# A change to a kernel

A Trainium2 kernel in raw Bass. Each change is traced through the code before it is run; then its result is given, and at the end why.

## The inputs

From the reference program:

~~~python
D_MODEL = 1024
BATCH = 1
SEQ = 256
DEPTH = 1
N_BRANCH = 4
BRANCH_W = D_MODEL // 4
HEAD_DIM = 64
POOL_WINDOWS = (2, 4, 8, 16)
POOL_GROUP = BRANCH_W // len(POOL_WINDOWS)
FOX_HEADS = BRANCH_W // HEAD_DIM
DSA_HEADS = BRANCH_W // HEAD_DIM
IDX_HEADS = 4
IDX_DIM = 64
DSA_TOPK = 256
CONV_W = 31
CONV_CH = BRANCH_W
N_GROUPS = 4
EXPERTS_PER_GROUP = 4
N_EXPERTS = N_GROUPS * EXPERTS_PER_GROUP
TOP_K_INNER = 2
D_FF_EXPERT = D_MODEL // 2
Q_BLOCK = 128
LN_EPS = 1e-5
NEG_INF = -1e30
DEEPNORM_ALPHA = (2.0 * DEPTH) ** 0.25
DEEPNORM_BETA = (8.0 * DEPTH) ** -0.25
SPLIT_SIZES = (
    BRANCH_W,
    FOX_HEADS * HEAD_DIM,
    FOX_HEADS * HEAD_DIM,
    FOX_HEADS * HEAD_DIM,
    FOX_HEADS,
    DSA_HEADS * HEAD_DIM,
    HEAD_DIM,
    HEAD_DIM,
    IDX_HEADS * IDX_DIM,
    IDX_DIM,
    IDX_HEADS,
    2 * CONV_CH,
    N_BRANCH * D_MODEL,
)
P_TOTAL = sum(SPLIT_SIZES)
kernel_name = "hybrid_pool_fox_dsa_conv_hmoe_deepnorm"
def setup_inputs(seed: int = 0) -> dict:
    key = jax.random.key(seed)
    ks = jax.random.split(key, 32)
    L, D = DEPTH, D_MODEL
    f32 = jnp.float32
    nrm = lambda k, shape, s: (jax.random.normal(k, shape, f32) * s)
    return {
        "x": nrm(ks[0], (BATCH, SEQ, D), 1.0),
        "ln_in_g": 1.0 + nrm(ks[1], (D,), 0.05),
        "ln_in_b": nrm(ks[2], (D,), 0.05),
        "w_in": nrm(ks[3], (L, D, P_TOTAL), D ** -0.5),
        "b_forget": 3.0 + nrm(ks[4], (L, FOX_HEADS), 0.5),
        "b_gate": nrm(ks[5], (L, N_BRANCH * D), 0.1),
        "pool_w": nrm(ks[6], (L, len(POOL_WINDOWS), POOL_GROUP, POOL_GROUP), POOL_GROUP ** -0.5),
        "pool_scale": 1.0 + nrm(ks[7], (L, BRANCH_W), 0.1),
        "conv_dw": nrm(ks[8], (L, CONV_W, CONV_CH), CONV_W ** -0.5),
        "conv_b": nrm(ks[9], (L, CONV_CH), 0.02),
        "conv_ln_g": 1.0 + nrm(ks[10], (L, CONV_CH), 0.05),
        "conv_ln_b": nrm(ks[11], (L, CONV_CH), 0.05),
        "w_branch": nrm(ks[12], (L, N_BRANCH, BRANCH_W, D), BRANCH_W ** -0.5),
        "w_out": nrm(ks[13], (L, D, D), D ** -0.5 * DEEPNORM_BETA),
        "ln1_g": 1.0 + nrm(ks[14], (L, D), 0.05),
        "ln1_b": nrm(ks[15], (L, D), 0.05),
        "router_g": nrm(ks[16], (L, D, N_GROUPS), D ** -0.5),
        "router_g_b": nrm(ks[17], (L, N_GROUPS), 0.01),
        "router_e": nrm(ks[18], (L, D, N_EXPERTS), D ** -0.5),
        "router_e_b": nrm(ks[19], (L, N_EXPERTS), 0.01),
        "expert_w_gate": nrm(ks[20], (L, N_EXPERTS, D, D_FF_EXPERT), D ** -0.5),
        "expert_w_up": nrm(ks[21], (L, N_EXPERTS, D, D_FF_EXPERT), D ** -0.5),
        "expert_w_down": nrm(ks[22], (L, N_EXPERTS, D_FF_EXPERT, D), D_FF_EXPERT ** -0.5 * DEEPNORM_BETA),
        "ln2_g": 1.0 + nrm(ks[23], (L, D), 0.05),
        "ln2_b": nrm(ks[24], (L, D), 0.05),
    }
def setup_inputs(seed=0):
    import zlib
    import numpy as np
    out = dict(_drawn_inputs(seed))
    spreads = {}
    factors = {'b_forget': 37.096,
     'b_gate': 3.403,
     'conv_b': 5.38,
     'conv_ln_g': 3.383,
     'conv_ln_b': 5.323,
     'router_g_b': 24.32,
     'router_e_b': 24.201}
    for name, (base, spread) in spreads.items():
        noise = np.random.default_rng([zlib.crc32(name.encode()), seed]).standard_normal(out[name].shape)
        drawn = base * np.exp(spread * noise) if base else spread * noise
        out[name] = __import__('jax').numpy.asarray(drawn.astype(out[name].dtype))
    for name, factor in factors.items():
        out[name] = (out[name] * factor).astype(out[name].dtype)
    return out
~~~

## The kernel

This version passes the check below. Parts that the changes do not touch are left out, as marked.

~~~python
import concourse.bass as bass
from concourse import mybir
from contextlib import ExitStack
def hybrid_trunk_kernel(nc: bass.Bass, a: dict, out: bass.AP):
    F32 = mybir.dt.float32
    I32 = mybir.dt.int32
    ALU = mybir.AluOpType
    ACT = mybir.ActivationFunctionType
    AX = mybir.AxisListType
    P = 128
    T, D = a["x"].shape[1], a["x"].shape[2]
    TB = T // P
    KC = D // P
    HALF = 512
# ... lines 15 to 22 left out
    NE = a["router_e"].shape[2]
    EPG = NE // NG
    DFF = a["expert_w_gate"].shape[3]
    FC = DFF // P
    PAIRS = NE // 2
    GROUPS = NE // 4
    BODY = 4
    CAP = 64
    PASSES = T // CAP
# ... lines 32 to 36 left out
    ALPHA = 2.0 ** 0.25
# ... lines 38 to 40 left out
    sizes = dict(pool=BW, fq=BW, fk=BW, fv=BW, ff=NH, dq=BW, dk=DH, dv=DH, iq=BW, ik=DH, iw=NH,
                 conv=2 * BW, gate=NB * D)
    col, at = {}, 0
    for name, n in sizes.items():
        col[name] = at
        at += n
    x_v = a["x"][0].rearrange("(t p) d -> p t d", p=P)
# ... lines 48 to 55 stand in the diff
    for name, src in (("ln_in_g", a["ln_in_g"].rearrange("(c p) -> c p", p=P)),
                      ("ln_in_b", a["ln_in_b"].rearrange("(c p) -> c p", p=P)),
                      ("conv_dw", a["conv_dw"][0].rearrange("w (c p) -> (w c) p", p=P)),
                      ("pool_scale", a["pool_scale"][0].rearrange("(c p) -> c p", p=P)),
# ... lines 60 to 70 left out
    with ctx:
        def sb(name, shape, dt=F32):
            return ctx.enter_context(nc.sbuf_tensor(name, shape, dt))
        def sem(name):
            return ctx.enter_context(nc.semaphore(name))
        SLOTS = 6
        RING = 8
# ... lines 78 to 80 left out
        ring = sb("ring", [P, RING, KC * HALF])
# ... lines 82 to 85 left out
        def early(part, shape, rows=P):
# ... lines 87 to 99 left out
        lnp = sb("lnp", [P, 2, D])
        hn = sb("hn", [P, TB, D])
        work = sb("work", [P, TB, D])
# ... lines 103 to 105 left out
        ident = sb("ident", [P, P])
# ... lines 107 to 150 left out
        lg = early(2, [TB, NG + NE])
        xg = early(2, [KC, 2 * P])
        rt = early(2, [16, TB, NE])
        rq = early(2, [5, TB * (NG + NE)])
        rv = early(2, [3, TB * (NG + 1)])
        rankp = early(2, [PASSES * GROUPS + 1, TB, 4])
        wpair = early(2, [PASSES * PAIRS + 1, TB, 2])
        wcur = early(2, [TB, 2])
        wslot = early(2, [1])
        silu_g = early(2, [DFF])
        assert place[2] <= KC * HALF
# ... lines 162 to 166 left out
        disp = moe_rounded(TB * 4 * CAP).rearrange("p (t e s) -> p t e s", t=TB, e=4)
        comb = moe_rounded(2 * TB * P).rearrange("p (i n) -> p i n", i=2)
        yhi = moe_rounded(D)
        ylo = moe_rounded(D)
# ... lines 171 to 178 stand in the diff
        bank = ctx.enter_context(nc.psum_tensor("bank", [P, 8, HALF], F32))
        def pair_bank(i):
            return bank[:, i:i + 2, :].rearrange("p a (j k) -> p (a j) k", j=2)
        s_x = [sem(f"x_loaded{t}") for t in range(TB)]
# ... lines 183 to 187 left out
        s_lnp = sem("ln_params_loaded")
# ... lines 189 to 220 left out
        s_idx = sem("indexer_scores_in_psum")
# ... lines 222 to 256 left out
        s_h1 = sem("layer1_output_ready")
        s_rtT = sem("router_logits_by_channel_in_psum")
# ... lines 259 to 264 left out
        s_tot = sem("expert_totals_in_psum")
        s_tab = sem("tables_ready")
        s_np = sem("passes_known")
        s_h1hi = sem("layer1_output_rounded")
        s_h1lo = sem("layer1_output_rest_rounded")
        m_zero = sem("first_merge_operands_cleared")
# ... lines 271 to 278 stand in the diff
        m_u = sem("expert_up_in_psum")
        m_silu = sem("expert_silu_done")
        m_h = sem("expert_hidden_ready")
        m_hT = sem("expert_hidden_turned")
# ... lines 283 to 288 stand in the diff
        m_ylo = sem("expert_output_rest_rounded")
        m_c = sem("combined_in_psum")
        m_acc = sem("residual_sum_begun_or_added_to")
        s_dch = sem("vector_chain")
# ... lines 293 to 300 left out
        FRONT = {"s_idx": (0, 2), "s_dsa": (1, 4), "s_fox": (2, 1), "s_val": (3, 2), "s_conv": (4, 1),
# ... lines 302 to 313 left out
        def loaded(eng, name):
            eng.wait_ge(s_slot[SLOT[name]], LOADED[name])
        def rounded_slot(s):
            return rounded[s][:, :].rearrange("p (k n) -> p k n", n=HALF)
# ... lines 318 to 325 left out
        QUARTER = KC * HALF // 4
# ... lines 327 to 330 left out
        USED = {"s_idx": (s_unit, 2), "s_dsa": (s_unit, 4), "s_fox": (s_unit, 6), "s_val": (s_unit, 8),
                "s_conv": (s_unit, 10)}
        USED.update({f"g{t}": (s_gate, 2 * t + 2) for t in range(8)})
        USED.update({f"wb{q}": (s_up, 8 * q + 8) for q in range(2)})
        def slot_free(eng, name):
# ... lines 336 to 348 stand in the diff
                eng.dma_start(expert_slot(s)[:, e], src[:, e]).then_inc(s_slot[s], 8 * 2)
        @block.sync
        def _(sp):
            for t in range(TB):
                sp.dma_start(work[:, t, :], x_v[:, t, :]).then_inc(s_x[t], 16)
            d = slot("s_idx", IDXC)
# ... lines 355 to 369 left out
            def load_bgate(t):
# ... lines 371 to 374 left out
                sp.dma_start(bgate[:, t % 2, :],
                             a["b_gate"][0][c:c + HALF].partition_broadcast(P)).then_inc(s_bg[t % 2], 16)
            for t in range(8):
# ... lines 378 to 380 left out
                sp.dma_start(slot(f"g{t}"), w_in[:, :, c:c + HALF]).then_inc(s_slot[SLOT[f"g{t}"]], 16)
# ... lines 382 to 404 left out
            def load_pairs(body, half, first):
                for n in range(first, BODY * 6):
                    pair, part = divmod(n, 6)
                    before, bpart = divmod(n - RING + BODY * 6, 6)
                    sp.wait_ge(PART_USED[bpart], body * BODY + before - BODY + 1)
# ... lines 410 to 412 left out
            sp.wait_ge(s_np, 1)
# ... lines 414 to 418 left out
            sp.wait_ge(s_h1, TB)
            sp.dma_start(ln1p[:, 0, :], a["ln2_g"][0].partition_broadcast(P)).then_inc(s_lnp, 16)
            sp.dma_start(ln1p[:, 1, :], a["ln2_b"][0].partition_broadcast(P)).then_inc(s_lnp, 16)
            sp.wait_ge(s_fin, 1)
            sp.dma_start(out_v[:, 0, :], work[:, 0, :]).then_inc(s_out, 16)
            sp.wait_ge(s_fin, 2)
            sp.dma_start(out_v[:, 1, 0:HALF], work[:, 1, 0:HALF]).then_inc(s_out, 16)
            sp.wait_ge(s_fin2, 1)
            sp.dma_start(out_v[:, 1, HALF:D], work[:, 1, HALF:D]).then_inc(s_out, 16)
            sp.wait_ge(s_out, 16 * 3)
        @block.gpsimd
        def _(pool):
            n = [0]
            def link(ins):
                n[0] += 1
                ins.then_inc(s_pch, 1)
                pool.wait_ge(s_pch, n[0])
# ... lines 436 to 457 left out
            def affine(t, dst, lnp, done):
                link(pool.tensor_tensor(dst[:, t, :], work[:, t, :], lnp[:, 0, :], ALU.mult))
                pool.tensor_tensor(dst[:, t, :], dst[:, t, :], lnp[:, 1, :], ALU.add).then_inc(done, 1)
# ... lines 461 to 463 left out
            pool.dma_start(rbias[:, 0:NG], a["router_g_b"][0].partition_broadcast(P)).then_inc(s_small, 16)
            pool.dma_start(rbias[:, NG:NG + NE], a["router_e_b"][0].partition_broadcast(P)).then_inc(s_small, 16)
# ... lines 466 to 468 left out
            pool.wait_ge(s_lnp, 32)
# ... lines 470 to 477 left out
            for name in ("s_val", "s_conv"):
                for q in range(4):
                    c = slice(q * QUARTER, (q + 1) * QUARTER)
                    pool.wait_ge(s_whi[name], q + 1)
                    pool.tensor_tensor(rounded[SLOT[name]][:, c], ring[:, SLOT[name], c],
                                       rounded[ROUNDED_AT[name]][:, c], ALU.subtract).then_inc(s_wlo[name], 1)
            def tile_rest(t):
                for q in range(4):
                    c = slice(q * QUARTER, (q + 1) * QUARTER)
                    pool.wait_ge(s_hi, 4 * t + q + 1)
                    pool.tensor_tensor(rounded[SLOT[f"g{t}"]][:, c], ring[:, SLOT[f"g{t}"], c],
                                       rounded[tile_part(t, 0)][:, c], ALU.subtract).then_inc(s_lo[1], 1)
            def gate_bias(t):
# ... lines 491 to 494 left out
                pool.tensor_tensor(g, g, bgate[:, t % 2, :].unsqueeze(1).broadcast_to([P, TB, HALF]),
                                   ALU.add).then_inc(s_gbias, 1)
# ... lines 497 to 500 left out
            for q in range(4):
                c = slice(q * QUARTER, (q + 1) * QUARTER)
                pool.wait_ge(s_wbhi, q + 1)
                pool.tensor_tensor(rounded[SLOT["wb1"]][:, c], ring[:, SLOT["wb1"], c],
                                   rounded[WB_PART[1][0]][:, c], ALU.subtract).then_inc(s_wblo[1], 1)
            for j in range(2):
                for q in range(4):
                    c = slice(q * QUARTER, (q + 1) * QUARTER)
                    pool.wait_ge(s_wohi, 4 * j + q + 1)
                    pool.tensor_tensor(rounded[SLOT[f"wo{j}"]][:, c], ring[:, SLOT[f"wo{j}"], c],
                                       rounded[WO_PART[j][0]][:, c], ALU.subtract).then_inc(s_wolo, 1)
            pool.wait_ge(s_mix, 4 * NB)
            pool.memset(comb[:, :, :].bitcast(F32), 0.0).then_inc(m_zero, 1)
            pool.memset(moe_r[:, moe_at[0] - 2 * D:moe_at[0]].bitcast(F32), 0.0).then_inc(m_ylo, 1)
            pool.wait_ge(s_lnp, 64)
# ... lines 516 to 525 stand in the diff
            link(pool.tensor_tensor(o, o, ln1p[:, 0, HALF:D], ALU.mult))
            pool.tensor_tensor(o, o, ln1p[:, 1, HALF:D], ALU.add).then_inc(s_fin2, 1)
        @block.scalar
        def _(act):
# ... lines 530 to 534 left out
            def turned_rows(t, turned, bk, gain, bias, done, k0=0):
                act.wait_ge(turned, t + 1)
                for k in range(k0, k0 + KC // 2):
                    c = k - k0
                    last = act.activation(hT[:, k, t * P:(t + 1) * P],
                                          bank[:, bk + 2 * t + k0 // (KC // 2), c * P:(c + 1) * P],
                                          ACT.Identity, bias=vcol[:, ROW[bias] + k:ROW[bias] + k + 1],
                                          scale=vcol[:, ROW[gain] + k:ROW[gain] + k + 1])
                last.then_inc(done, 1)
# ... lines 544 to 556 stand in the diff
                return bank[:, unit_bank[name], :].rearrange("p (c t) -> p c t", c=2)
            def relu(b):
                act.wait_ge(s_idx, b + 1)
# ... lines 560 to 564 left out
            act.activation(iqT[:, :, :], u, ACT.Copy).then_inc(s_uout["iq"], 1)
            u = unit("ikdk")
            for src, dst in ((slice(0, DH), ikT), (slice(DH, P), dkT)):
                for half in (slice(0, DH), slice(DH, P)):
                    last = act.activation(dst[half, :], u[src, 0, :], ACT.Copy)
# ... lines 570 to 572 left out
            act.activation(hT_part[0], hT[:, :, :], ACT.Copy).then_inc(s_hThi, 1)
            def unit_rounded(name, used=None):
                if used:
                    act.wait_ge(s_unit, used)
                loaded(act, name)
# ... lines 578 to 583 left out
            act.activation(misc[:, :, :], u[:, :, 0:DH + 2 * NH], ACT.Copy).then_inc(s_uout["misc"], 1)
            relu(0)
            act.wait_ge(s_ls, 1)
            act.activation(fs[:, 2], fs[:, 1], ACT.Exp, scale=-1.0).then_inc(s_lsa, 1)
            u = unit("dq")
            act.activation(dqT[:, :, :], u, ACT.Copy, scale=SCALE).then_inc(s_uout["dq"], 1)
# ... lines 590 to 604 left out
            act.activation(fqT[:, :, :], u, ACT.Copy, scale=SCALE).then_inc(s_uout["fq"], 1)
            u = unit("fk")
            act.activation(fkT[:, :, :], u, ACT.Copy).then_inc(s_uout["fk"], 1)
            unit_rounded("s_conv", 6)
            u = unit("fv")
            act.activation(fv[:, :, :], u, ACT.Copy).then_inc(s_uout["fv"], 1)
# ... lines 611 to 620 left out
            def turned(kc):
# ... lines 622 to 627 left out
                act.activation(probT[:, kc, :], bank[:, 6, :], ACT.Copy).then_inc(s_pTo, 1)
            def branch(i):
                act.wait_ge(s_pv, 2 * (i + 1))
                act.activation(brT[:, 1 + i], bank[:, 7, :].rearrange("p (j t) -> p j t", j=2),
                               ACT.Copy).then_inc(s_att, 1)
            def gate_out(t, b):
# ... lines 634 to 636 left out
                act.activation(g[:, b, nb, :], bank[:, b, :], ACT.Copy).then_inc(s_gout, 1)
# ... lines 638 to 640 left out
            act.activation(poolv[:, :, PADP:PADP + T], u, ACT.Copy).then_inc(s_uout["pool"], 1)
# ... lines 642 to 696 left out
            act.dma_start(ln1p[:, 0, :], a["ln1_g"][0].partition_broadcast(P)).then_inc(s_lnp, 16)
            act.dma_start(ln1p[:, 1, :], a["ln1_b"][0].partition_broadcast(P)).then_inc(s_lnp, 16)
            act.wait_ge(s_czT, 1)
            for c in range(2):
                last = act.activation(brT[:, 3, c, :], bank[:, 7, c * T:(c + 1) * T], ACT.Silu,
                                      bias=vcol[:, ROW["conv_ln_b"] + c:ROW["conv_ln_b"] + c + 1],
                                      scale=vcol[:, ROW["conv_ln_g"] + c:ROW["conv_ln_g"] + c + 1])
# ... lines 704 to 713 left out
            def merged_rounded(i):
                act.wait_ge(s_mT, i + 1)
                act.activation(merged_part[0][:, 2 * i:2 * i + 2, :],
                               bank[:, 4 + i % 2, :].rearrange("p (c t) -> p c t", c=2), ACT.Copy)\
                    .then_inc(s_mTo, 1)
            def w_out_rounded(j, quarters):
                loaded(act, f"wo{j}")
                for q in quarters:
                    c = slice(q * QUARTER, (q + 1) * QUARTER)
                    act.activation(rounded[WO_PART[j][0]][:, c], ring[:, SLOT[f"wo{j}"], c], ACT.Copy)\
# ... lines 724 to 734 left out
            turned_rows(0, s_zT, 4, "ln1_g", "ln1_b", s_h1Ta)
            root(1)
            turned_rows(0, s_zT, 4, "ln1_g", "ln1_b", s_h1Ta, KC // 2)
# ... lines 738 to 770 stand in the diff
            root(1)
            act.wait_ge(s_shift, 1)
            act.activation(work[:, 1, HALF:D], acc[:, 1, HALF:D], ACT.Identity, bias=mv[:, 1, 5:6],
                           scale=mv[:, 1, 4:5]).then_inc(s_zlast, 1)
        @block.tensor
        def _(pe):
            def stay_warm(bk, n):
                for _ in range(n):
                    pe.transpose(bank[:, bk, 0:P], ident[:, :], ident[:, :])
# ... lines 780 to 782 left out
            pe.transpose(bank[:, 4, 0:NIN], vrows[0:NIN, :], ident[0:NIN, 0:NIN]).then_inc(s_vT, 1)
            def turn_rows(ready, bk, done):
                for t in range(TB):
                    pe.wait_ge(ready, t + 1)
                    for k in range(KC):
                        c = k % (KC // 2)
                        last = pe.transpose(bank[:, bk + 2 * t + k // (KC // 2), c * P:(c + 1) * P],
                                            work[:, t, k * P:(k + 1) * P], ident[:, :])
# ... lines 791 to 871 left out
            pe.transpose(bank[:, 7, 0:NROW], vrows[:, :], ident[0:NROW, 0:NROW]).then_inc(s_vT, 1)
# ... lines 873 to 1052 left out
            for t in range(TB):
# ... lines 1054 to 1059 left out
                last.then_inc(s_rtT, 1)
            for t in range(TB):
                pe.wait_ge(s_rtTo, t + 1)
                last = pe.transpose(bank[:, 2, t * 32:t * 32 + NG + NE], lgT[0:NG + NE, t * P:(t + 1) * P],
                                    ident[0:NG + NE, 0:NG + NE])
# ... lines 1065 to 1068 left out
            o = bank[:, 1, 0:TB * NE]
            pe.matmul(o[:, 0:TB * NE], tri[:, P:2 * P], mask.rearrange("p t e -> p (t e)"),
                      start=True, stop=False)
            pe.matmul(o[:, NE:2 * NE], tri[:, 2 * P:3 * P], mask[:, 0, :], start=False, stop=True)\
                .then_inc(s_rank, 1)
            pe.matmul(bank[:, 7, 0:NE], tri[:, 2 * P:3 * P], mask[:, 0, :], start=True, stop=False)
            pe.matmul(bank[:, 7, 0:NE], tri[:, 2 * P:3 * P], mask[:, 1, :], start=False, stop=True)\
                .then_inc(s_tot, 1)
            def gather(b):
                for k in (2 * b, 2 * b + 1):
                    for t in range(TB):
                        for part in (h1hi, h1lo):
                            last = pe.matmul(bank[:, 2 + b % 2, (k % 2) * 2 * P:(k % 2 + 1) * 2 * P],
                                             part[:, t, k * P:(k + 1) * P],
# ... lines 1083 to 1089 stand in the diff
                        last = pe.matmul(bank[:, MERGED_IN[2 * half + t], :], comb[:, before % 2, t * P:(t + 1) * P],
                                         part[:, half * HALF:(half + 1) * HALF], start=(part is yhi),
                                         stop=(part is ylo))
                    last.then_inc(m_c, 1)
            pe.wait_ge(m_disp, 1)
            pe.wait_ge(s_h1hi, TB)
# ... lines 1096 to 1105 stand in the diff
            npass = pe.value_load(npass_i[0:1, 0:1], min_val=1, max_val=PASSES)
            with pe.Fori(0, pe.snap(npass * (PAIRS // BODY))) as body:
                for j in range(BODY):
                    it = body * BODY + j
                    group = body * (BODY // 2) + j // 2
                    def weights(part):
                        load = 6 * j + part
                        s = load % RING
                        each = BODY * 6 // RING
                        pe.wait_ge(s_slot[s], body * (32 * each) + FIRST[s] + 32 * (load // RING + 1))
# ... lines 1116 to 1169 stand in the diff
                pe.wait_ge(m_ylo, pairs * 2 + half)
                merge(BODY + 1, half)
        @block.vector
        def _(dve):
            n = [0]
            def chain(ins):
# ... lines 1176 to 1178 left out
            def link(ins):
                dve.wait_ge(s_dch, chain(ins))
# ... lines 1181 to 1183 left out
            def row_var(t, parts):
                link(dve.bn_aggr(mv[:, t, 0:2], stats[:, t, 0:parts, :]))
                dve.tensor_scalar(mv[:, t, 2:3], mv[:, t, 1:2], EPS, None, ALU.add).then_inc(s_var, 1)
            def row_stats(t, src, width):
                parts = (width + HALF - 1) // HALF
# ... lines 1189 to 1202 left out
            for t in range(TB):
                inverse_std(t)
                normalise(t, work[:, t, :], work[:, t, :]).then_inc(s_z, 1)
# ... lines 1206 to 1220 left out
            dve.tensor_tensor(hT_part[1], hT[:, :, :], hT_part[0], ALU.subtract).then_inc(s_hTlo, 1)
# ... lines 1222 to 1234 left out
            dve.tensor_scalar(fs[:, 3], fs[:, 2], 1.0, None, ALU.add).then_inc(s_ls, 1)
# ... lines 1236 to 1257 left out
            def tile_rest(t):
                for q in range(4):
                    c = slice(q * QUARTER, (q + 1) * QUARTER)
                    dve.wait_ge(s_hi, 4 * t + q + 1)
                    dve.tensor_tensor(rounded[SLOT[f"g{t}"]][:, c], ring[:, SLOT[f"g{t}"], c],
                                      rounded[tile_part(t, 0)][:, c], ALU.subtract).then_inc(s_lo[0], 1)
# ... lines 1264 to 1266 left out
            dve.scalar_tensor_tensor(out=fs[:, 5], in0=fs[:, 0], scalar=0.0, in1=fs[:, 4],
                                     op0=ALU.min, op1=ALU.subtract).then_inc(s_lsb, 1)
# ... lines 1269 to 1281 left out
            dve.scalar_tensor_tensor(out=fbias1[:, :, :], in0=pair_bank(0), scalar=-1.0,
                                     in1=causal[:, :].unsqueeze(1).broadcast_to([P, NH, T]),
                                     op0=ALU.mult, op1=ALU.add).then_inc(s_cumo, 1)
# ... lines 1285 to 1345 left out
            dve.tensor_tensor(hpad[:, :, PADC:PADC + T], bank[:, 3, :].rearrange("p (c t) -> p c t", c=2),
                              glu[:, :, :], ALU.mult).then_inc(s_uout["conva"], 1)
# ... lines 1348 to 1395 left out
            for q in range(4):
                c = slice(q * QUARTER, (q + 1) * QUARTER)
                link(dve.tensor_copy(rounded[WB_PART[0][0]][:, c], ring[:, SLOT["wb0"], c]))
                dve.tensor_tensor(rounded[SLOT["wb0"]][:, c], ring[:, SLOT["wb0"], c],
                                  rounded[WB_PART[0][0]][:, c], ALU.subtract).then_inc(s_wblo[0], 1)
            dve.wait_ge(s_cbr, 1)
            split_branch(3)
            def merged_rest(i):
                dve.wait_ge(s_mTo, i + 1)
                c = slice(2 * i, 2 * i + 2)
                dve.tensor_tensor(merged_part[1][:, c, :],
                                  bank[:, 4 + i % 2, :].rearrange("p (c t) -> p c t", c=2),
                                  merged_part[0][:, c, :], ALU.subtract).then_inc(s_mTlo, 1)
            i = 0
            for dq in range(2):
                g = gates[:, dq, :].rearrange("p (t n c) -> p t n c", t=TB, n=NB)
                for t in range(TB):
# ... lines 1413 to 1415 left out
                    for nb in range(NB):
# ... lines 1417 to 1420 left out
                        if nb:
                            link(ins)
                            dve.tensor_tensor(o, o, tmp[:, nb % 2, :], ALU.add).then_inc(s_mix, 1)
# ... lines 1424 to 1431 left out
            def residual(t, j):
                dve.wait_ge(s_o, 2 * j + t + 1)
                c = slice(j * HALF, (j + 1) * HALF)
                link(dve.scalar_tensor_tensor(out=work[:, t, c], in0=hn[:, t, c], scalar=ALPHA,
                                              in1=bank[:, 2 * t + j, :], op0=ALU.mult, op1=ALU.add))
            for t in range(TB):
                residual(t, 0)
                half_stats(t, work[:, t, 0:HALF], 0)
            for t in range(TB):
                residual(t, 1)
                half_stats(t, work[:, t, HALF:D], 1)
                row_var(t, 2)
                inverse_std(t)
                normalise(t, work[:, t, :], work[:, t, :]).then_inc(s_z1, 1)
            turned_rows(1, s_zT, 4, "ln1_g", "ln1_b", s_h1Td)
# ... lines 1447 to 1452 stand in the diff
                                   rbias[:, :].unsqueeze(1).broadcast_to([P, TB, NG + NE]), ALU.add))
            assert NG == EPG
            NR = NG + 1
            rows = TB * NR
            order = desc4[:, :].unsqueeze(1).broadcast_to([P, rows, EPG])
            def first_max(v, val, hot, s):
                link(dve.tensor_reduce(val, v, AX.X, ALU.max))
                link(dve.tensor_tensor(s, v, val.unsqueeze(2).broadcast_to([P, rows, EPG]), ALU.is_equal))
                link(dve.tensor_tensor(s, s, order, ALU.mult))
                link(dve.tensor_reduce(rv[:, 2, :], s, AX.X, ALU.max))
# ... lines 1463 to 1470 left out
            link(dve.scalar_tensor_tensor(out=v2, in0=hot1, scalar=TAKEN, in1=v1, op0=ALU.mult, op1=ALU.add))
# ... lines 1472 to 1474 left out
            link(dve.tensor_tensor(chosen, hot1, hot2, ALU.add))
            dve.tensor_tensor(R[12].rearrange("p t (g j) -> p t g j", g=NG), hotg4, by_group(chosen),
                              ALU.mult).then_inc(s_mask, 1)
            top = rv[:, :, :].rearrange("p i (t r) -> p i t r", t=TB)
# ... lines 1479 to 1484 stand in the diff
            slots = slot_no[:, :].unsqueeze(1).broadcast_to([P, 4, CAP])
            def dispatch(group):
                for t in range(TB):
                    r = rankp[:, bass.ds(group, 1), t, :].rearrange("p o e -> p (o e)")
                    last = dve.tensor_tensor(disp[:, t], slots, r.unsqueeze(2).broadcast_to([P, 4, CAP]),
                                             ALU.is_equal)
                last.then_inc(m_disp, 1)
            def pair_weights(it):
                dve.tensor_copy(wcur[:, :, :], wpair[:, bass.ds(it, 1), :, :].rearrange("p o t e -> p (o t) e"))\
                    .then_inc(m_wcur, 1)
            def pass_ranks(q):
                for t in range(TB):
                    last = dve.tensor_scalar(rankp[:, q * GROUPS:(q + 1) * GROUPS, t, :],
                                             R[14][:, t].rearrange("p (i e) -> p i e", e=4),
                                             -1.0 - CAP * q, None, ALU.add)
# ... lines 1500 to 1505 stand in the diff
            link(dve.tensor_scalar(R[10][:, :, 1:NR], e2, 1.0, None, ALU.add))
            link(dve.reciprocal(R[10][:, :, 0:NR], R[10][:, :, 0:NR]))
            link(dve.tensor_tensor(R[9][:, :, 0:NG], R[10][:, :, 1:NR],
                                   R[10][:, :, 0:1].broadcast_to([P, TB, NG]), ALU.mult))
            link(dve.tensor_tensor(R[9][:, :, NG:2 * NG], R[9][:, :, 0:NG], e2, ALU.mult))
            for hot, c in ((hot1, 0), (hot2, NG)):
                link(dve.tensor_tensor(by_group(hot), by_group(hot), R[9][:, :, c:c + NG].unsqueeze(3)
                                       .broadcast_to([P, TB, NG, EPG]), ALU.mult))
# ... lines 1514 to 1556 stand in the diff
                    dve.tensor_copy(wslot[CAP:P, :], bank[CAP:P, 7, TB * P + 1:TB * P + 2]).then_inc(m_cTo, 1)
                    if j % 2:
                        dispatch(group + 1)
                    dve.wait_ge(m_cTo, it + 1)
                    dve.wait_ge(m_u, it + 1)
                    dve.wait_ge(m_silu, it + 1)
                    dve.scalar_tensor_tensor(out=hexp[:, :], in0=silu_g[:, :], scalar=wslot[:, 0:1],
                                             in1=bank[:, 1, :], op0=ALU.mult, op1=ALU.mult).then_inc(m_h, 1)
                    dve.wait_ge(m_acc, it * 4 + 2)
                    for i in range(4):
# ... lines 1567 to 1587 stand in the diff
            for i in range(4):
                half, t = divmod(i, 2)
                dve.wait_ge(m_c, pairs * 4 + i + 1)
                link(merged(i))
                half_stats(t, acc[:, t, half * HALF:(half + 1) * HALF], half)
                if half:
                    row_var(t, 2)
            def scaled(t, c):
                link(dve.scalar_tensor_tensor(out=work[:, t, c], in0=acc[:, t, c], scalar=mv[:, t, 0:1],
                                              in1=ln1p[:, 0, c], op0=ALU.subtract, op1=ALU.mult))
                dve.scalar_tensor_tensor(out=work[:, t, c], in0=work[:, t, c], scalar=mv[:, t, 4:5],
                                         in1=ln1p[:, 1, c], op0=ALU.mult, op1=ALU.add).then_inc(s_fin, 1)
            inverse_std(0)
            inverse_std(1)
            dve.tensor_scalar(mv[:, 1, 5:6], mv[:, 1, 0:1], mv[:, 1, 4:5], -1.0, ALU.mult, ALU.mult)\
                .then_inc(s_shift, 1)
            scaled(0, slice(0, D))
            scaled(1, slice(0, HALF))
_INS = ["x", "ln_in_g", "ln_in_b", "w_in", "b_forget", "b_gate", "pool_w", "pool_scale", "conv_dw", "conv_b",
# ... lines 1607 to 1625 left out
~~~

## The check

Each version is built for the chip and then run in the instruction-level simulator with its race detector on. The run must end, and the outputs must be finite and agree with the reference within bounds. A version can fail by a data race, a semaphore race, a deadlock, NaN or inf, wrong values, a read of memory that it has not written, or a refusal by the build. The simulator fills memory that was never written with NaN and refuses most reads of bytes that still belong to an earlier tile. The race detector takes semaphore waits and drains, with what follows from them, as order. Queue order serves between TensorE's matmuls and transposes, except in the row-tile case below; on another engine it does not order a compute instruction's write after an earlier compute instruction's read, whatever the distance. It also counts as data races, when nothing orders them, two engines on one PSUM bank and 32-partition quadrant, reads included; two matmuls from different row tiles of one tiling mode into one bank and quadrant; and two Pool instructions in which different Q7 cores both read or both write the same 16 partitions, the cores being counted from each operand's start partition. A wait on an engine's compute instruction covers its earlier compute instructions. Most reads of SBUF or PSUM bytes last written under another tensor's name are refused, padding included.

## Change 1, to the kernel above

~~~diff
--- before.py
+++ after.py
@@ -48,8 +48,8 @@
     w_in = a["w_in"][0].rearrange("(k p) n -> p k n", p=P)
     w_br = a["w_branch"][0].rearrange("n (k p) d -> p (n k) d", p=P)
     w_out = a["w_out"][0].rearrange("(k p) d -> p k d", p=P)
-    e_gate = a["expert_w_gate"][0].rearrange("e (k p) f -> p e k f", p=P)
-    e_up = a["expert_w_up"][0].rearrange("e (k p) f -> p e k f", p=P)
+    e_gate = a["expert_w_gate"][0].rearrange("e (j p i) f -> p e j (i f)", p=P, i=2)
+    e_up = a["expert_w_up"][0].rearrange("e (j p i) f -> p e j (i f)", p=P, i=2)
     e_down = a["expert_w_down"][0].rearrange("e (k p) d -> p e k d", p=P)
     out_v = out[0].rearrange("(t p) d -> p t d", p=P)
     vec_src, ROW, at = [], {}, 0
@@ -171,8 +171,13 @@
         place[2] = KC * HALF + moe_at[0]
         hexp = early(2, [DFF])
         hexT = early(2, [FC * P])
+        MERGED_IN = (2, 3, 0, 7)
         h1lo = rounded[RING + 2][:, 0:TB * D].rearrange("p (t n) -> p t n", t=TB)
         h1hi = rounded[RING + 2][:, TB * D:2 * TB * D].rearrange("p (t n) -> p t n", t=TB)
+        def by_row_pair(t):
+            return work[:, t, :].rearrange("p (j q i) -> p j i q", i=2, q=P)
+        def part_rows(part, t):
+            return part[:, t, :].rearrange("p (j i q) -> p j i q", i=2, q=P)
         npass_f = sb("npass_f", [P, 8])
         npass_i = sb("npass_i", [P, 1], I32)
         acc = hn
@@ -271,8 +276,8 @@
         m_disp = sem("dispatch_ready")
         m_wcur = sem("pair_weights_copied")
         m_xg = sem("tokens_gathered")
-        m_xga = sem("gathered_out_by_scalar")
-        m_xgd = sem("gathered_out_by_vector")
+        m_xga = sem("first_or_third_gathered_chunks_out")
+        m_xgd = sem("second_or_fourth_gathered_chunks_out")
         m_g0 = sem("expert_gate_first_chunks_used")
         m_g = sem("expert_gate_in_psum")
         m_u0 = sem("expert_up_first_chunks_used")
@@ -283,6 +288,7 @@
         m_hTo = sem("expert_hidden_turned_out")
         m_cT = sem("combine_turned")
         m_cTo = sem("combine_turned_out")
+        m_d0 = sem("expert_down_first_chunks_used")
         m_y0 = sem("expert_output_first_half_in_psum")
         m_y = sem("expert_output_in_psum")
         m_yhi = sem("expert_output_rounded")
@@ -336,13 +342,11 @@
             if BEFORE[name]:
                 eng.wait_ge(*USED[BEFORE[name]])
         def expert_slot(s):
-            return ring[:, s, :].rearrange("p (e k n) -> p e k n", e=2, n=HALF)
+            return ring[:, s, :].rearrange("p (e j n) -> p e j n", e=2, n=D)
         def expert_part(pair, part):
-            e, h = slice(2 * pair, 2 * pair + 2), part % 2
-            if part < 4:
-                return (e_gate, e_up)[part // 2][:, e, h * FC:(h + 1) * FC, :]
-            return e_down[:, e, :, h * HALF:(h + 1) * HALF]
-        PART_USED = (m_g0, m_g, m_u0, m_u, m_y0, m_y)
+            e, h = slice(2 * pair, 2 * pair + 2), slice(2 * (part % 2), 2 * (part % 2) + 2)
+            return (e_gate, e_up, e_down)[part // 2][:, e, h, :]
+        PART_USED = (m_g0, m_g, m_u0, m_u, m_d0, m_y)
         def load_part(eng, s, pair, part):
             src = expert_part(pair, part)
             for e in range(2):
@@ -516,10 +520,6 @@
             for t in range(TB):
                 pool.wait_ge(s_zT, t + 1)
                 affine(t, work, ln1p, s_h1)
-            for t in range(TB):
-                pool.wait_ge(s_h1hi, t + 1)
-                pool.wait_ge(s_rtT, TB)
-                pool.tensor_tensor(h1lo[:, t, :], work[:, t, :], h1hi[:, t, :], ALU.subtract).then_inc(s_h1lo, 1)
             pool.wait_ge(s_lnp, 96)
             pool.wait_ge(s_zlast, 1)
             o = work[:, 1, HALF:D]
@@ -544,13 +544,14 @@
             for r, src in vec_src[:2]:
                 act.dma_start(vrows[r:r + src.shape[0], :], src).then_inc(s_vin, 16)
             act.dma_start(bforget[:, :], a["b_forget"][0].partition_broadcast(P)).then_inc(s_bf, 16)
-            act.dma_start(lnp[:, 0, :], a["ln_in_g"].partition_broadcast(P)).then_inc(s_lnp, 16)
-            act.dma_start(lnp[:, 1, :], a["ln_in_b"].partition_broadcast(P)).then_inc(s_lnp, 16)
             root(0)
             root(1)
             act.wait_ge(s_vcol, 1)
             for t in range(TB):
                 turned_rows(t, s_xT, 0, "ln_in_g", "ln_in_b", s_hTa)
+            loaded(act, "s_idx")
+            act.dma_start(lnp[:, 0, :], a["ln_in_g"].partition_broadcast(P)).then_inc(s_lnp, 16)
+            act.dma_start(lnp[:, 1, :], a["ln_in_b"].partition_broadcast(P)).then_inc(s_lnp, 16)
             unit_bank = {u: 2 + i % 2 for i, u in enumerate(UNITS)}
             def unit(name):
                 act.wait_ge(s_unit, UNITS.index(name) + 1)
@@ -738,33 +739,36 @@
             turned_rows(1, s_zT, 4, "ln1_g", "ln1_b", s_h1Ta)
             for t in range(TB):
                 act.wait_ge(s_h1, t + 1)
-                act.activation(h1hi[:, t, :], work[:, t, :], ACT.Copy).then_inc(s_h1hi, 1)
+                act.activation(part_rows(h1hi, t), by_row_pair(t), ACT.Copy).then_inc(s_h1hi, 1)
+            for t in range(TB):
+                act.activation(acc[:, t, :], work[:, t, :], ACT.Copy, scale=ALPHA).then_inc(m_acc, 1)
             act.wait_ge(s_re, 1)
             act.activation(rt[:, 8, :, 0:2 * NG + 1], rt[:, 7, :, 0:2 * NG + 1], ACT.Exp).then_inc(s_rex, 1)
             def gathered(b):
-                act.activation(xg[:, 2 * b:2 * b + 2, :].rearrange("p k s -> p (k s)"), bank[:, 2, :], ACT.Copy)\
-                    .then_inc(m_xga, 1)
-            for b in (0, 2):
-                act.wait_ge(m_xg, b + 1)
-                gathered(b)
+                return act.activation(xg[:, 2 * b:2 * b + 2, :].rearrange("p k s -> p (k s)"),
+                                      bank[:, 2 + b % 2, :], ACT.Copy)
+            act.wait_ge(m_xg, 1)
+            gathered(0).then_inc(m_xga, 1)
+            act.wait_ge(m_xg, 2)
+            gathered(1).then_inc(m_xgd, 1)
             act.wait_ge(s_np, 1)
             npass = act.value_load(npass_i[0:1, 0:1], min_val=1, max_val=PASSES)
             with act.Fori(0, act.snap(npass * (PAIRS // BODY))) as body:
                 for j in range(BODY):
                     it = body * BODY + j
                     group = body * (BODY // 2) + j // 2
+                    if j % 2 == 0:
+                        act.wait_ge(m_xg, group * 4 + 3)
+                        gathered(2).then_inc(m_xga, 1)
                     act.wait_ge(m_g, it + 1)
                     act.activation(silu_g[:, :], bank[:, 0, :], ACT.Silu).then_inc(m_silu, 1)
                     act.wait_ge(m_hT, it + 1)
                     act.activation(hexT[:, :], bank[:, 4, :], ACT.Copy).then_inc(m_hTo, 1)
-                    if j % 2:
-                        act.wait_ge(m_xg, group * 4 + 5)
-                        gathered(0)
                     act.wait_ge(m_y0, it + 1)
                     act.activation(yhi[:, 0:HALF], bank[:, 5, :], ACT.Copy).then_inc(m_yhi, 1)
                     if j % 2:
-                        act.wait_ge(m_xg, group * 4 + 7)
-                        gathered(2)
+                        act.wait_ge(m_xg, group * 4 + 5)
+                        gathered(0).then_inc(m_xga, 1)
                     act.wait_ge(m_y, it + 1)
                     act.activation(yhi[:, HALF:D], bank[:, 6, :], ACT.Copy).then_inc(m_yhi, 1)
             root(0)
@@ -1083,7 +1087,6 @@
                                              disp[:, t].rearrange("p e s -> p (e s)"),
                                              start=(t == 0 and part is h1hi), stop=(t == TB - 1 and part is h1lo))
                 last.then_inc(m_xg, 1)
-            MERGED_IN = (5, 0, 6, 7)
             def merge(before, half):
                 for t in range(TB):
                     for part in (yhi, ylo):
@@ -1096,10 +1099,6 @@
             pe.wait_ge(s_h1lo, TB)
             gather(0)
             gather(1)
-            pe.wait_ge(m_xga, 1)
-            gather(2)
-            pe.wait_ge(m_xgd, 1)
-            gather(3)
             pe.wait_ge(m_zero, 1)
             pe.wait_ge(m_ylo, 1)
             pe.wait_ge(s_np, 1)
@@ -1116,54 +1115,64 @@
                         return expert_slot(s)
                     own = disp[:, :, 2 * (j % 2):2 * (j % 2) + 2, :].bitcast(F32)
                     pe.wait_ge(m_acc, it * 4 + 2)
-                    pe.wait_ge(m_wcur, it + 1)
-                    for t in range(TB):
-                        pe.transpose(bank[:, 7, t * P:(t + 1) * P], own[:, t].rearrange("p e s -> p (e s)"),
-                                     ident[:, :])
-                    for t in range(TB):
-                        last = pe.matmul(bank[:, 7, TB * P:TB * P + 2], own[:, t].rearrange("p e s -> p (e s)"),
-                                         wcur[:, t, :], start=(t == 0), stop=(t == TB - 1))
-                    last.then_inc(m_cT, 1)
                     for part in range(4):
-                        if part < 2:
-                            pe.wait_ge(m_xga, group * 2 + 1 + part)
-                            pe.wait_ge(m_xgd, group * 2 + 1 + part)
+                        if part == 1:
+                            if j % 2 == 0:
+                                pe.wait_ge(m_xga, group * 2 + 1)
+                                gather(2)
+                                pe.wait_ge(m_xgd, group * 2 + 1)
+                                gather(3)
+                            pe.wait_ge(m_wcur, it + 1)
+                            for t in range(TB):
+                                pe.transpose(bank[:, 7, t * P:(t + 1) * P], own[:, t].rearrange("p e s -> p (e s)"),
+                                             ident[:, :])
+                            for t in range(TB):
+                                last = pe.matmul(bank[:, 7, TB * P:TB * P + 2],
+                                                 own[:, t].rearrange("p e s -> p (e s)"),
+                                                 wcur[:, t, :], start=(t == 0), stop=(t == TB - 1))
+                            last.then_inc(m_cT, 1)
                         h = part % 2
                         w = weights(part)
                         for k in range(FC):
+                            if part < 2 and k % 2 == 0:
+                                pe.wait_ge((m_xga, m_xgd)[k // 2], group * 2 + 1 + part)
                             for e in range(2):
                                 c = P * (j % 2) + CAP * e
                                 last = pe.matmul(bank[CAP * e:CAP * e + CAP, part // 2, :],
-                                                 xg[:, FC * h + k, c:c + CAP], w[:, e, k, :],
+                                                 xg[:, FC * h + k, c:c + CAP],
+                                                 w[:, e, k // 2, k % 2 * HALF:(k % 2 + 1) * HALF],
                                                  start=(h == 0 and k == 0), stop=(h == 1 and k == FC - 1))
                         last.then_inc(PART_USED[part], 1)
-                    pe.wait_ge(m_silu, it + 1)
                     pe.wait_ge(m_cTo, it + 1)
-                    for half in range(2):
-                        pe.wait_ge(m_ylo, it * 2 + half)
-                        merge(j + 1, half)
+                    pe.wait_ge(m_ylo, it * 2)
+                    merge(j + 1, 0)
                     pe.wait_ge(m_h, it + 1)
                     for f in range(FC):
                         last = pe.transpose(bank[:, 4, f * P:(f + 1) * P], hexp[:, f * P:(f + 1) * P],
                                             ident[:, :])
                     last.then_inc(m_hT, 1)
-                    if j % 2:
-                        pe.wait_ge(m_disp, group + 2)
-                        gather(0)
-                        gather(1)
-                    pe.wait_ge(m_hTo, it + 1)
-                    for half in range(2):
-                        w = weights(4 + half)
-                        pe.wait_ge(m_acc, it * 4 + 3 + 2 * half)
-                        for f in range(FC):
+                    pe.wait_ge(m_silu, it + 1)
+                    pe.wait_ge(m_ylo, it * 2 + 1)
+                    merge(j + 1, 1)
+                    def down(half, part):
+                        w = weights(4 + part)
+                        for f in (2 * part, 2 * part + 1):
                             for e in range(2):
                                 last = pe.matmul(bank[CAP * e:CAP * e + CAP, 5 + half, :],
                                                  hexT[:, f * P + CAP * e:f * P + CAP * e + CAP],
-                                                 w[:, e, f, :], start=(f == 0), stop=(f == FC - 1))
-                        last.then_inc(PART_USED[4 + half], 1)
-                        if j % 2:
-                            pe.wait_ge((m_xga, m_xgd)[half], group * 2 + 3)
-                            gather(2 + half)
+                                                 w[:, e, f % 2, half * HALF:(half + 1) * HALF],
+                                                 start=(f == 0), stop=(f == FC - 1))
+                        return last
+                    pe.wait_ge(m_hTo, it + 1)
+                    down(0, 0)
+                    down(1, 0).then_inc(m_d0, 1)
+                    down(0, 1).then_inc(m_y0, 1)
+                    if j % 2:
+                        pe.wait_ge(m_disp, group + 2)
+                        pe.wait_ge(m_acc, it * 4 + 4)
+                        gather(0)
+                        gather(1)
+                    down(1, 1).then_inc(m_y, 1)
             pairs = pe.snap(npass * PAIRS)
             pe.wait_ge(m_acc, pairs * 4 + 2)
             for half in range(2):
@@ -1447,6 +1456,12 @@
             for t in range(TB):
                 dve.wait_ge(s_rtT, t + 1)
                 dve.tensor_copy(lgT[0:NG + NE, t * P:(t + 1) * P], bank[0:NG + NE, t, 0:P]).then_inc(s_rtTo, 1)
+            def layer1_rest(t):
+                dve.wait_ge(s_h1hi, t + 1)
+                dve.tensor_tensor(part_rows(h1lo, t), by_row_pair(t), part_rows(h1hi, t), ALU.subtract)\
+                    .then_inc(s_h1lo, 1)
+            dve.wait_ge(s_rtT, TB)
+            layer1_rest(0)
             dve.wait_ge(s_rt, 1)
             R = [rt[:, i] for i in range(16)]
             link(dve.tensor_tensor(lg, bank[:, 2, 0:TB * 32].rearrange("p (t n) -> p t n", t=TB)[:, :, 0:NG + NE],
@@ -1479,6 +1494,7 @@
             link(dve.tensor_tensor(R[7][:, :, 0:NG], lg[:, :, 0:NG],
                                    top[:, 0, :, 0:1].broadcast_to([P, TB, NG]), ALU.subtract))
             dve.tensor_tensor(R[7][:, :, NG:NG + NR], top[:, 1], top[:, 0], ALU.subtract).then_inc(s_re, 1)
+            layer1_rest(1)
             dve.wait_ge(s_rank, 1)
             ranks = bank[:, 1, 0:2 * NE].rearrange("p (t e) -> p t e", t=TB)
             link(dve.tensor_tensor(R[14], ranks, R[12], ALU.mult))
@@ -1500,6 +1516,14 @@
                 return last
             link(pass_ranks(0))
             dispatch(0)
+            dve.memset(npass_f[:, 0:1], 1.0)
+            dve.wait_ge(s_tot, 1)
+            link(dve.tensor_reduce(npass_f[:, 6:7], bank[:, 7, 0:NE], AX.X, ALU.max))
+            for q in range(1, PASSES):
+                last = dve.tensor_scalar(npass_f[:, q:q + 1], npass_f[:, 6:7], CAP * q + 0.5, None, ALU.is_gt)
+            link(last)
+            link(dve.tensor_reduce(npass_f[:, PASSES:PASSES + 1], npass_f[:, 0:PASSES], AX.X, ALU.add))
+            dve.tensor_copy(npass_i[:, :], npass_f[:, PASSES:PASSES + 1]).then_inc(s_np, 1)
             dve.wait_ge(s_rex, 1)
             e2 = R[8][:, :, NG + 1:NG + NR]
             link(dve.tensor_reduce(R[10][:, :, 0], R[8][:, :, 0:NG], AX.X, ALU.add))
@@ -1514,43 +1538,35 @@
             link(dve.tensor_tensor(by_group(hot1), by_group(hot1), by_group(hot2), ALU.add))
             link(dve.tensor_tensor(R[13].rearrange("p t (g j) -> p t g j", g=NG), hotg4, by_group(hot1),
                                    ALU.mult))
-            dve.memset(npass_f[:, 0:1], 1.0)
-            dve.wait_ge(s_tot, 1)
-            link(dve.tensor_reduce(npass_f[:, 6:7], bank[:, 7, 0:NE], AX.X, ALU.max))
-            for q in range(1, PASSES):
-                last = dve.tensor_scalar(npass_f[:, q:q + 1], npass_f[:, 6:7], CAP * q + 0.5, None, ALU.is_gt)
-            link(last)
-            link(dve.tensor_reduce(npass_f[:, PASSES:PASSES + 1], npass_f[:, 0:PASSES], AX.X, ALU.add))
-            dve.tensor_copy(npass_i[:, :], npass_f[:, PASSES:PASSES + 1]).then_inc(s_np, 1)
-            dve.memset(rankp[:, PASSES * GROUPS], -1.0)
-            dve.memset(wpair[:, PASSES * PAIRS], 0.0)
-            for q in range(PASSES):
-                if q:
-                    pass_ranks(q)
+            def pass_weights(q):
                 for t in range(TB):
                     last = dve.tensor_copy(wpair[:, q * PAIRS:(q + 1) * PAIRS, t, :],
                                            R[13][:, t].rearrange("p (i e) -> p i e", e=2))
+                return last
+            link(pass_weights(0))
+            pair_weights(0)
+            dve.memset(rankp[:, PASSES * GROUPS], -1.0)
+            dve.memset(wpair[:, PASSES * PAIRS], 0.0)
+            for q in range(1, PASSES):
+                pass_ranks(q)
+                last = pass_weights(q)
             link(last)
             def gathered(b):
                 dve.tensor_copy(xg[:, 2 * b:2 * b + 2, :].rearrange("p k s -> p (k s)"), bank[:, 3, :])\
                     .then_inc(m_xgd, 1)
-            pair_weights(0)
-            for b in (1, 3):
-                dve.wait_ge(m_xg, b + 1)
-                gathered(b)
-            dve.wait_ge(s_h1, TB)
-            for t in range(TB):
-                dve.tensor_scalar(acc[:, t, :], work[:, t, :], ALPHA, None, ALU.mult).then_inc(m_acc, 1)
             def merged(i):
                 half, t = divmod(i, 2)
                 o = acc[:, t, half * HALF:(half + 1) * HALF]
-                return dve.tensor_tensor(o, o, bank[:, (5, 0, 6, 7)[i], :], ALU.add)
+                return dve.tensor_tensor(o, o, bank[:, MERGED_IN[i], :], ALU.add)
             dve.wait_ge(s_np, 1)
             npass = dve.value_load(npass_i[0:1, 0:1], min_val=1, max_val=PASSES)
             with dve.Fori(0, dve.snap(npass * (PAIRS // BODY))) as body:
                 for j in range(BODY):
                     it = body * BODY + j
                     group = body * (BODY // 2) + j // 2
+                    if j % 2 == 0:
+                        dve.wait_ge(m_xg, group * 4 + 4)
+                        gathered(3)
                     dve.wait_ge(m_cT, it + 1)
                     dve.tensor_copy(comb[:, j % 2, :], bank[:, 7, 0:TB * P])
                     dve.tensor_copy(wslot[0:CAP, :], bank[0:CAP, 7, TB * P:TB * P + 1])
@@ -1567,21 +1583,15 @@
                         dve.wait_ge(m_c, it * 4 + i + 1)
                         merged(i).then_inc(m_acc, 1)
                     dve.wait_ge(m_wcur, it + 1)
-                    if j % 2:
-                        dve.wait_ge(m_xg, group * 4 + 6)
-                        gathered(1)
-                    if j < BODY - 1:
-                        pair_weights(it + 1)
+                    pair_weights(it + 1)
                     for half in range(2):
                         dve.wait_ge(m_yhi, it * 2 + half + 1)
                         c = slice(half * HALF, (half + 1) * HALF)
                         dve.tensor_tensor(ylo[:, c], bank[:, 5 + half, :], yhi[:, c], ALU.subtract)\
                             .then_inc(m_ylo, 1)
-                    if j % 2:
-                        dve.wait_ge(m_xg, group * 4 + 8)
-                        gathered(3)
-                    if j == BODY - 1:
-                        pair_weights(it + 1)
+                        if j % 2 and half == 0:
+                            dve.wait_ge(m_xg, group * 4 + 6)
+                            gathered(1)
             pairs = dve.snap(npass * PAIRS)
             dve.wait_ge(m_acc, pairs * 4 + 2)
             dve.wait_ge(s_lnp, 96)
~~~

### Trace

1. Hunks in diff order.
   - `e_gate`/`e_up` use row order (j p i).
   - `MERGED_IN` becomes (2, 3, 0, 7); `by_row_pair` and `part_rows` are added.
   - `m_d0` is added; `expert_slot`, `expert_part` and `PART_USED` change shape and order.
   - Pool loses the `h1lo` subtraction; the `lnp` loads move later on ScalarE.
   - ScalarE writes permuted `h1hi`, takes over `acc`, and does gathered 0, 1 (prologue) and 2, 0 (loop).
   - TensorE moves gathers 2 and 3 into even j, puts merges in banks 2, 3, 0, 7, and interleaves the down matmuls.
   - VectorE gains `layer1_rest`, an earlier `s_np`, a split of `wpair`, and gathered 3 and 1 in the loop.

2. Does the row permutation agree on both sides? Weight row is j*256 + 2p + i. `by_row_pair` puts feature j*256 + 2q + i at position j*256 + i*128 + q, so chunk 2j+i, partition q. In part h, k uses chunk 4h+k and the slice `w[:, e, k // 2, k % 2 * HALF:...]`, with j = 2h + k//2 and i = k%2. For h=1, k=3: chunk 7, j=3, i=1. They agree. The slot is 2 x 2 x 1024 = 4096 elements, the full ring row. For down, part 4+p holds f = 2p, 2p+1, and `f % 2` picks the row. Agrees.

3. Are the new operands legal? `part_rows(h1lo, t), by_row_pair(t)` has three free dims per operand. The Trainium skill names 3-D patterns for a tensor-tensor instruction. The passing `R[9]...unsqueeze(3)` operand already has three free dims that do not collapse (steps 16, 1, 0), so the same form is encodable. All operands are in SBUF, at full partitions.

4. Is `layer1_rest` ordered? It waits `s_h1hi` >= t+1, whose ScalarE producer waited `s_h1`, so the Pool writes of `work` are covered. `dve.wait_ge(s_rtT, TB)` replaces the removed Pool wait. TensorE still waits `s_h1lo` >= TB. ScalarE writes `h1hi` for both t before waiting `s_re`, so `layer1_rest(0)` ahead of `s_rt` makes no cycle.

5. `acc` is `hn`. Could ScalarE overwrite it while `residual` still reads? ScalarE has waited `s_h1` 1 and 2; those follow `s_zT`, which follows `s_z1`, which VectorE raises after the residual. Ordered. VectorE's `dve.wait_ge(m_acc, it * 4 + 2)` at it=0 covers ScalarE's two increments, and its own come afterwards, so no increment mix.

6. The `lnp` loads wait on `turned_rows` and `s_idx`. Neither printed line depends on `lnp`, and Pool's `s_lnp` 32 is still served before the `ln1p` loads on the same queue. The intermediate lines are left out, so ordering of the later increments beyond that stays as unseen as it was.

7. The prologue on VectorE: `link(pass_weights(0))` precedes `pair_weights(0)`, so wpair entry 0 is complete. The remaining writes end in `link(last)` before the loop. Bank 7 totals are read before `s_np`, and TensorE waits `s_np` before bank 7 is rewritten.

8. Gather counts. Prologue: `m_xg`=2, `m_xga`=1, `m_xgd`=1 (the last from ScalarE). Group g, even j: TensorE waits `m_xga` and `m_xgd` 2g+1, raising `m_xg` to 4g+3 and 4g+4; ScalarE copies chunk pair 2, VectorE pair 3, giving 2g+2 each. Odd j: `m_xg` 4g+5, 4g+6; pairs 0 and 1 give 2g+3. Part 0 waits 2g+1, part 1 waits 2g+2. The values fit at g=0 and g=1. VectorE's first `m_xgd` increment follows TensorE's wait on ScalarE's, so that pair is ordered.

9. Are `xg` and `disp` overwritten too soon? `gathered(0)` at odd j waits `m_xg`, raised after parts 0 to 3. `dispatch(group + 1)` waits `m_cT` of odd j, after all gathers and transposes of the group. Closed.

10. Bank reuse inside the loop, it=0. Bank 2 takes gather(0), then gather(2) after `m_xga` 1, then merge(1, 0) after part 1 waited `m_xga` 2 and `m_xgd` 2. Bank 0 takes merge half 1 after `m_silu`, bank 7 after `m_cTo`. At j=1, gather(0) and gather(1) wait `m_acc` it*4+4, so merged(0) and merged(1) have read banks 2 and 3. Banks 5 and 6 are rewritten after both `m_ylo` waits. Next, j=2 waits `m_xga` and `m_xgd` 3 before gather(2) and gather(3), which protects banks 2 and 3 again.

11. Deadlock? At odd j VectorE does all four merges, then ylo half 0, then waits `m_xg` 4g+6. TensorE reaches gather(1) having needed only `m_disp` and `m_acc`, both already raised by then. ScalarE waits `m_y0`, then `m_xg` 4g+5, then `m_y`, the order in which TensorE raises them. `m_d0` and `m_y` each rise once per pair, after both halves have read that part. No cycle.

12. What protects banks 2 and 3 at the loop exit? Take npass=1, so pairs=8 (PAIRS = 16/2) and last it=7, j=3. TensorE runs gather(0) into bank 2, gather(1) into bank 3, then `down(1, 1)`. ScalarE reads bank 2 in `gathered(0).then_inc(m_xga, 1)`, after yhi half 0. VectorE reads bank 3 in `gathered(1)`, after raising `m_ylo` for half 0.

13. After the loop TensorE executes `pe.wait_ge(m_acc, pairs * 4 + 2)` = 34, met by the merges of it=7, which precede those reads. Then `pe.wait_ge(m_ylo, pairs * 2 + half)` = 16 for half 0. `m_ylo` starts at 1 and gains 2 per pair: 15 before it=7, 16 at ylo half 0 of it=7. Then `merge(BODY + 1, 0)` writes `MERGED_IN[0]` = 2 and `MERGED_IN[1]` = 3.

14. Does `m_ylo` 16 imply the two gathered reads are done? For VectorE, `gathered(1)` stands after the ylo instruction that gives 16, so no. For ScalarE, ylo half 0 waits `m_yhi` 15, the yhi half 0 copy that stands before `gathered(0)`, so no. There is no `m_xga` or `m_xgd` wait after the loop. In the loop the next even j supplies it; at the exit nothing does. Both merge writes are therefore unordered against reads of the same bank and all quadrants. The PSUM page of the Trainium skill treats different engines on one bank and quadrant as a collision unless a semaphore guards it.

15. The old `MERGED_IN` (5, 0, 6, 7) kept the tail off banks 2 and 3, so this exposure is new. Could the loop end act as a barrier? The printed body counts semaphores across iterations (`body * BODY`), with no reset or cross-engine barrier, so no order comes from it.

16. Weighing: layout, counts, `acc`, `xg` and `disp` close. One fault stands, the final merges into banks 2 and 3 against the last, unneeded `gathered(0)` and `gathered(1)`. VectorE's read of bank 3 lacks an order on every schedule, and the detector should report it as a PSUM race. The values would probably be plausible otherwise. The forecast is a data race.

Verdict before the run: it fails with a data race (chance of passing: 6 in 100).

### Result

The version failed with a data race.

~~~text
PsumBankConflict: PSUM bank conflict (core 0): PE WRITE(bank) and the earlier Activation READ(bank) both use PSUM bank 2, partitions 0-31, and nothing orders them: the earlier instruction is Activation instruction #210 and engine PE is only synchronized with Activation instructions through #209.
Prior Instruction I-986 : ACT Activation wait:S[tokens_gathered]>=R[Activation_tmp_983] out=[dt.float32@gates_set+296:[[8192, 128], [1, 512]]] in=[dt.float32@bank_set+1024:[[4096, 128], [1, 512]], 0, 1, 0] func=ActivationFunctionType.Copy  update:S[first_or_third_gathered_chunks_out]++1
Current Instruction I-2915 :  PE Matmult wait:S[expert_output_rest_rounded]>=R[PE_tmp_2912] out=[dt.float32@bank_set+1024:[[4096, 128], [1, 512]]] in=[dt.float32r@rounded9_set+1024:[[4096, 128], [1, 512]], dt.float32r@rounded9_set+768:[[4096, 128], [1, 128]]] start_tensor_calc=True stop_tensor_calc=False tile_size=(128, 128) tile_position=(0, 0) 
~~~

## Trying a fix

Step 14 found it: PE WRITE is `merge(BODY + 1, 0)` into PSUM bank 2 behind the `m_ylo` wait (`expert_output_rest_rounded`), Activation READ #210 the last `gathered(0)`. Bank 3 has the same gap against VectorE. Both last counts, `pairs + 1`, must be awaited before the final merges.

~~~diff
--- before.py
+++ after.py
@@ -1176,4 +1176,6 @@
             pairs = pe.snap(npass * PAIRS)
             pe.wait_ge(m_acc, pairs * 4 + 2)
+            pe.wait_ge(m_xga, pairs + 1)
+            pe.wait_ge(m_xgd, pairs + 1)
             for half in range(2):
                 pe.wait_ge(m_ylo, pairs * 2 + half)
~~~

Each semaphore starts at 1 and gains 2 per group of two pairs, so both end at `pairs + 1`, raised by the last reads of banks 2 and 3. Those reads need only gathers already issued by TensorE, so no deadlock arises, and no later increment can race. The remaining risk is a fault hidden behind the first, in the final merges or the values; the layout and the loop counts appear sound. Chance of passing: 89 in 100.

The patched version passed the check.

The pass confirms that the two waits order both final merges behind the last reads of banks 2 and 3; neither was tested alone, and the patched version was not run on a chip. It cures the fault and keeps the change, giving up the overlap of those merges with the last copies. The forecast's "need only gathers already issued by TensorE" is false: ScalarE's read also stands behind `m_y0`, VectorE's behind `m_yhi`. Neither closes a cycle.

## Why change 1 failed

Rule, from the PSUM page and the message: two engines on one bank and quadrant need an order, reads included. In the kernel before the change `MERGED_IN = (5, 0, 6, 7)` kept the final merges off the banks of the gathered chunks.

On a chip an overlap raises `PSUM_COLLISION` by that page; how often it would happen is not run.

The trace in hindsight. Step 14 decided it, with step 12 naming the reads.

Step 11 is false in "having needed only `m_disp` and `m_acc`": before `gather(1)` TensorE also waits for, among others, `m_cTo`, `m_h`, `m_silu`, `m_ylo`, `m_hTo` and the weight loads; its no-cycle finding stands. Step 1 is false in that VectorE gains gathered 3 and 1 in the loop: it had both there, and `gathered(3)` moves from odd to even j. Step 13's "which precede those reads" holds for VectorE's read; of the four merges only the first two are ordered before ScalarE's, since `gather(0)` waits for `m_acc` 32. Steps 5 and 6 rest partly on left-out lines.

Step 16 put the VectorE read foremost, while the run stopped at ScalarE's. The patched version's pass settles, for the simulator, the doubts on layout, operands, counts and deadlock.

To carry over. When accumulators move into PSUM banks that a prefetch also uses, follow the last trip: the prefetch for a group that never comes is still read, and where the code after the loop writes those banks, it needs the wait that the next trip would have supplied, or another order that covers the reads.
